# A change to a kernel

A Trainium2 kernel in raw Bass. Each change is traced through the code before it is run; then its result is given, and at the end why.

## The inputs

From the reference program:

~~~python
D_MODEL = 1024
BATCH = 1
SEQ = 512
DEPTH = 2
CTX_LEN = 256
GRID_W = 64
N_EVEN = (DEPTH + 1) // 2
N_ODD = DEPTH // 2
EPS = 1e-6
D_FOURIER = D_MODEL // 2
N_FOURIER_GROUPS = 4
FOURIER_GROUP_DIM = D_FOURIER // N_FOURIER_GROUPS
D_HYENA = D_MODEL // 2
HYENA_EMB_DIM = 33
HYENA_BANDS = (HYENA_EMB_DIM - 1) // 2
HYENA_FILTER_WIDTH = 64
HYENA_TARGET = 1e-2
HYENA_FAST_DECAY_PCT = 0.3
HYENA_SLOW_DECAY_PCT = 1.5
HYENA_MIN_DECAY = math.log(HYENA_TARGET) / HYENA_FAST_DECAY_PCT
HYENA_MAX_DECAY = math.log(HYENA_TARGET) / HYENA_SLOW_DECAY_PCT
MLA_HEADS = 16
Q_LORA_RANK = 256
KV_LORA_RANK = 128
QK_NOPE_DIM = 64
QK_ROPE_DIM = 32
V_HEAD_DIM = 64
QK_HEAD_DIM = QK_NOPE_DIM + QK_ROPE_DIM
ROPE_THETA = 10000.0
Q_BLOCK = 128
D_FF = 2816
N_MEM = 256
DA_HEADS = 4
DA_HEAD_DIM = 64
DA_V_DIM = 2 * DA_HEAD_DIM
DA_WIDTH = DA_HEADS * DA_V_DIM
HG_HEADS = 4
HG_DK = 128
HG_DV = 128
HG_WIDTH = HG_HEADS * HG_DV
HG_CHUNK = 64
HG_MIN_FORGET = 1e-20
MX_HEADS = 4
CONV_W = 3
def setup_inputs(seed=0):
    out = dict(first_inputs(seed))
    for name, value in second_inputs(seed + 1).items():
        if name != "x":
            out[name + "_2"] = value
    return out
def setup_inputs(seed=0):
    import zlib
    import numpy as np
    out = dict(_drawn_inputs(seed))
    spreads = {}
    factors = {'ctx': 3.252,
     'norm1': 7.996,
     'norm2': 33.733,
     'b_mod': 3.244,
     'ffn_conv_b': 64.0,
     'hy_conv_b': 8.0,
     'hy_filt_b1': 8.0,
     'hy_filt_b2': 8.0,
     'hy_filt_b3': 8.0,
     'hy_freq': 8.0,
     'mla_q_a_norm': 63.108,
     'mla_kv_a_norm': 64.0,
     'mla_q_norm': 58.258,
     'mla_k_norm': 64.0,
     'da_lambda_2': 3.129,
     'da_norm_g_2': 33.149,
     'hg_lb_fwd_2': 8.0,
     'hg_lb_bwd_2': 8.0,
     'hg_norm_g_2': 29.293,
     'conv_b_2': 6.651,
     'mem_2': 4.727,
     'w_mem_kv_2': 4.661}
    for name, (base, spread) in spreads.items():
        noise = np.random.default_rng([zlib.crc32(name.encode()), seed]).standard_normal(out[name].shape)
        drawn = base * np.exp(spread * noise) if base else spread * noise
        out[name] = __import__('jax').numpy.asarray(drawn.astype(out[name].dtype))
    for name, factor in factors.items():
        out[name] = (out[name] * factor).astype(out[name].dtype)
    return out
~~~

## The kernel

This version passes the check below. Parts that the changes do not touch are left out, as marked.

~~~python
import math
from contextlib import ExitStack
from functools import partial
from itertools import chain, count
import numpy as np
import concourse.bass as bass
from concourse import mybir
ALU = mybir.AluOpType
ACT = mybir.ActivationFunctionType
AX = mybir.AxisListType.X
F32 = mybir.dt.float32
F32R = mybir.dt.float32r
# ... lines 13 to 15 left out
S = 512
# ... lines 17 to 28 left out
FRONT = 3
# ... lines 30 to 53 left out
    def at(self, *key):
        if not Steps.counted:
            return self.sem, self.value.get(key, 0)
        return self.sem, self.value[key]
# ... lines 58 to 110 left out
        before = self.former[key]
# ... lines 112 to 146 left out
class Ring:
# ... lines 148 to 171 left out
    def ask(self, upto):
        while self.asked < min(upto, len(self.splits)):
            src, n = self.splits[self.asked]
            for key, tile in self.carried.get(self.asked, ()):
                if key[1] == 2 * FRONT:
# ... lines 177 to 188 left out
        at = self.beside.setdefault(self.n, [])
        if name not in at:
            at.append(name)
    def ap(self, r):
        src, parts, n = self.order[r]
        return self.tile[0:parts, self.slot[r], 0:n]
# ... lines 195 to 210 left out
        self.last, self.kt = units[-1][0], units[-1][2]
class Linear:
    def __init__(self, ring, name):
        self.ring, self.name, self.groups = ring, name, []
# ... lines 215 to 238 left out
def program(nc, dr, out):
    ctx = ExitStack()
    with ctx:
# ... lines 242 to 247 left out
        ringt = sb("ring", [128, SLOTS, SLOT])
# ... lines 249 to 259 left out
        T = sb("T", [128, NT, 512])
# ... lines 261 to 275 left out
        ring = Ring(ringt, [sem(f"ring{i}_landed") for i in range(SLOTS)])
# ... lines 277 to 283 left out
        sv = works["seven"]
# ... lines 285 to 291 left out
        def buf(off, *dims):
            n = 1
            for d in dims:
                n *= d
            assert off + n <= ARENA, (off, n)
            a = AR[:, off:off + n]
            if len(dims) == 2:
                a = a.rearrange("p (a b) -> p a b", a=dims[0])
            elif len(dims) == 3:
                a = a.rearrange("p (a b c) -> p a b c", a=dims[0], b=dims[1])
            return a
# ... lines 303 to 310 left out
        def ffn_plan(name, wname, dname, i, nst):
            sizes = [6, 6, 5, 5] if nst == 2 else [11, 11]
            L = Linear(ring, name)
            L.sizes, L.bounds, L.nst, L.i = sizes, [sum(sizes[:p]) for p in range(len(sizes) + 1)], nst, i
# ... lines 315 to 323 left out
        def seven_plan(name, wname, dname, i):
            L = Linear(ring, name)
            L.sizes, L.nst, L.i, L.slots = [3, 4, 5, 5, 5], 1, i, 10
            L.bounds = [sum(L.sizes[:p]) for p in range(len(L.sizes) + 1)]
            up, down = dr[wname][i], dr[dname][i]
            L.rows(up, 0, 2 * FRONT, 8, kind="up")
            L.unit, L.downs, L.down_last = {}, {}, []
            def made(kind, j, n, loads=()):
                p = L.unit[kind, j] = len(ring.splits)
                ring.splits.append((None, n))
                ring.made[p] = (L, kind, j)
                if loads:
                    ring.carried[p] = [((L.name, x), up[x]) for j_ in loads for x in (2 * j_, 2 * j_ + 1)]
            rows = [(x, n) for x in range(len(L.sizes)) for n in range(8)]
            def some(at, n):
                for _ in range(n):
                    x, row = rows.pop(0)
                    L.rows(down, row, row + 1, L.sizes[x], per=6, k0=L.bounds[x], kind=x)
                    L.downs.setdefault(at, []).append(L.groups[-1])
                    if row == 7:
                        L.down_last.append(L.groups[-1].last)
            after = dict(zip(range(4, 22), (2, 2, 2, 2, 2, 2, 2, 1, 1, 2, 2, 2, 1, 1, 1, 1, 1, 1)))
            for j in range(FRONT, FT + 1):
                if j < FT:
                    made("11", j, 512, range(j, j + 2) if j == FRONT else range(j + 1, min(j + 2, FT)))
                if j > FRONT:
                    made("3 12", j - 1, 1024)
                if j < FT:
                    made("1 2", j, 1024)
                else:
                    some("between", 1)
                if j > FRONT:
                    made("4 22", j - 1, 1024)
                some(j, after.get(j, 0))
            some("end", len(rows))
            return L
        L_in = Linear(ring, "fh_in").rows(dr["fh_w_in"], 0, 2, 8)
        L_in.rows(dr["fh_w_in"], 4, 16, 8).rows(dr["fh_w_in"], 2, 4, 8)
        L_out = Linear(ring, "fh_out").rows(dr["fh_w_out"], 0, 8, 8)
        L_ffn0 = ffn_plan("ffn0", "ffn_w_up", "ffn_w_down", 0, 2)
        L_a = Linear(ring, "mla_a").rows(dr["mla_w_a"], 0, 3, 8)
        L_o = Linear(ring, "mla_o").rows(dr["mla_w_o"], 0, 8, 8)
        L_ffn1 = ffn_plan("ffn1", "ffn_w_up", "ffn_w_down", 1, 1)
        L_tok, L_mq, L_hg, L_hv, L_mix, L_ffb = [], [], [], [], [], []
        for l_ in range(2):
            t_ = Linear(ring, f"tok{l_}")
            for c_ in range(3):
                t_.group(c_, chunk("w_in_tok", l_, c_))
            L_tok.append(t_)
            L_mq.append(Linear(ring, f"mq{l_}").rows(dr["w_in_feat"][l_], 12, 16, 8))
            L_hg.append(Linear(ring, f"hg{l_}").rows(dr["w_in_feat"][l_], 0, 12, 8))
            t_ = Linear(ring, f"hv{l_}")
            for c_ in (3, 4):
                t_.group(c_, chunk("w_in_tok", l_, c_))
            L_hv.append(t_)
            L_mix.append(Linear(ring, f"mix{l_}").crossed(dr["w_out"][l_], 2, 12, 6).rows(dr["w_out"][l_], 2, 8, 12, per=6))
# ... lines 380 to 387 stand in the diff
                return ring.ap(r), ring.landed(r)
            L, kind, j = ring.made[p]
            gate, val = raw_tiles(L, j)
            if kind == "11":
                return ring.ap(gate)[:, 0:512], ring.landed(gate)
# ... lines 393 to 399 stand in the diff
                return ring.frees(ring.place.get(p, 0), steps, "low", p)
            up = steps.up("low", p)
            L, kind, j = ring.made[p]
            if kind in ("3 12", "4 22"):
                ring.frees_too(raw_tiles(L, j)[kind == "4 22"], steps)
            return up
        def low_done(p):
            return (split.v if p in in_vector else split.g).at("low", p)
        def rest_v(dve, p):
            n = ring.splits[p][1]
            dve.wait_ge(*split.a.at("high", p))
            dve.tensor_tensor(WL[:, p % SPLITS, 0:n], unit_source(p)[0], WH[:, p % SPLITS, 0:n],
                              ALU.subtract).then_inc(*low_up(split.v, p))
        def cast_to(act, upto):
            while ring.cast <= min(upto, len(ring.splits) - 1):
                p = ring.cast
                ring.cast += 1
                n = ring.splits[p][1]
                src, ready = unit_source(p)
                act.wait_ge(*ready)
                if p >= SPLITS:
                    act.wait_ge(*split.pe.at("used", p - SPLITS))
                act.copy(WH[:, p % SPLITS, 0:n], src).then_inc(*split.a.up("high", p))
        def rest_to(pool, upto):
            while ring.rest <= min(upto, len(ring.splits) - 1):
                p = ring.rest
                ring.rest += 1
                if p in in_vector:
                    continue
                n = ring.splits[p][1]
                pool.wait_ge(*split.a.at("high", p))
                pool.tensor_tensor(WL[:, p % SPLITS, 0:n], unit_source(p)[0], WH[:, p % SPLITS, 0:n],
                                   ALU.subtract).then_inc(*low_up(split.g, p))
        def pair_pe(pe, L, ins, pair):
            last_of(pair_pieces_pe(pe, L, ins, pair))
        def pair_pieces_pe(pe, L, ins, pair):
            opened = []
            for g in pair:
                streams = ins(g)
                (p, k0, k1), = g.units
                assert ring.next() == p and (k0, k1) == (0, g.kt)
                opened.append((g, streams, [bank.take(L.name, g.key, i) for i in range(len(streams))], p))
            for k in range(pair[0].kt):
                c = slice(k * 128, k * 128 + 128)
                for g, streams, bs, p in opened:
                    if k == 0:
                        pe.wait_ge(*low_done(p))
                    for i, (get, N, ready) in enumerate(streams):
                        o = PS[bs[i]][:, 0:N]
                        if k == 0:
                            pe.wait_ge(*bank.free(L.name, g.key, i))
# ... lines 451 to 460 left out
        def unit_pe(pe, L, g, unit, streams, bs, order=None):
# ... lines 462 to 499 left out
        def linear_pe(pe, L, ins, beside=None, groups=None, front=0):
# ... lines 501 to 694 left out
        def first_sums_pe(pe, name, N, r):
            b = bank.take("sum", name)
            pe.wait_ge(*bank.free("sum", name))
            pe.wait_ge(*nm.v.at("first", name, 7))
            pe.matmul(PS[b][:, 0:N], ones[:, :], T[:, r, 0:N], True, True).then_inc(*nm.pe.up("total", name))
        def totals_pe(pe, sums, beside):
            b = bank.take("sum", sums[0])
            pe.wait_ge(*bank.free("sum", sums[0]))
# ... lines 703 to 721 left out
                pool.tensor_copy(T[:, acc, 0:N], src).then_inc(*nm.g.up("add", name, k))
            else:
                pool.wait_ge(*nm.g.at("add", name, k - 1))
                pool.tensor_tensor(T[:, acc, 0:N], T[:, acc, 0:N], src, ALU.add).then_inc(*nm.g.up("add", name, k))
# ... lines 726 to 730 left out
        def whole_pe(pe, name, N, at, shared=None):
# ... lines 732 to 739 left out
        def root_v(dve, name, N, DD, r, eps):
            dve.wait_ge(*nm.pe.at("total", name))
            dve.tensor_scalar(T[:, r, 0:N], ps("sum", name)[:, 0:N], 1.0 / DD, eps, ALU.mult,
                              ALU.add).then_inc(*bank.emptied(("sum", name), nm.v, "ms", name))
# ... lines 744 to 830 left out
        def norm_v(dve, name, sts, c0, n):
            q, w = sts[0], sum(x.N for x in sts) // 4
# ... lines 833 to 836 left out
        def norm_a(act, name, sts, c0, n):
            root_a(act, sts[0].name, sum(x.N for x in sts) // 4, 0)
# ... lines 839 to 852 left out
        def ln_pe(pe, q, done):
            name = q.name
            mean, first, second = (bank.take(x, name) for x in ("mean", "first", "sum"))
            for x in ("mean", "first", "sum"):
# ... lines 857 to 872 left out
        def spread_v(dve, q):
# ... lines 874 to 876 left out
            dve.scalar_tensor_tensor(t, ps("sum", q.name)[:, 0:128], 1.0 / D, T[:, 2, 0:128], ALU.mult,
                                     ALU.subtract).then_inc(*bank.emptied(("sum", q.name), nm.v))
# ... lines 879 to 1057 left out
        def turn_u_pe(pe, s):
            L, LT = LEN[s]
            pe.wait_ge(*lin.v.at("in end"))
# ... lines 1061 to 1066 left out
        def tables_pe(pe):
# ... lines 1068 to 1073 left out
            pe.wait_ge(*lin.a.at("in end"))
# ... lines 1075 to 1460 left out
        def ffn_pe(pe, L, ready, beside=None):
# ... lines 1462 to 1468 left out
        def ffn_a(act, L, cw, cb, val_conv, down_a, end=lambda: None, beside=iter(())):
            slots = 8 if L.nst == 2 else 12
            for x, g in enumerate(L.groups):
# ... lines 1472 to 1478 left out
                n, val = nn // 2, nn % 2
                if val == 0 or val_conv:
                    for s in range(L.nst):
                        N = (S, SC)[s]
                        d = T[:, 2 + n % 2, 0:N] if val else gate_tile(L, n, s, val_conv)
# ... lines 1484 to 1487 left out
                        conv_a(act, fw.a, (L.name, nn, s), d, ps(L.name, g.key, s)[:, 0:N], cw(1, n + FT * val),
                               cb(n + FT * val))
                cast_to(act, g.last + 3)
                for s in range(L.nst):
                    d = gate_tile(L, n, s, val_conv)
                    if val == 0:
# ... lines 1494 to 1501 left out
            end()
            cast_to(act, g.last + 3)
        def ffn_v(dve, L, cw, val_conv, down_v, beside=iter(())):
            for x, g in enumerate(L.groups):
# ... lines 1506 to 1511 left out
                n, val = nn // 2, nn % 2
                for s in range(L.nst):
                    N = (S, SC)[s]
                    key, d = (L.name, g.key, s), gate_tile(L, n, s, val_conv)
                    if val == 0:
# ... lines 1517 to 1529 left out
                for s in range(L.nst):
                    if val:
# ... lines 1532 to 1535 left out
        def ffn_g(pool, L, down_g, end=lambda: None):
# ... lines 1537 to 1540 left out
            end()
# ... lines 1542 to 1544 left out
        def ffn1_v(dve, L, beside=iter(())):
# ... lines 1546 to 1548 left out
        def ffn1_a(act, L, sums, beside=iter(())):
# ... lines 1550 to 1559 left out
        def last_ffn_a(act, L, q, cw, cb, val_conv, beside=iter(())):
# ... lines 1561 to 1926 left out
        def lat_sum_v(dve, i):
# ... lines 1928 to 1931 left out
            dve.reciprocal(s8[:, 5:6], s8[:, 5:6]).then_inc(*att.v.up("sum", i))
        def lat_scale_g(pool, i):
            pool.wait_ge(*att.v.at("sum", i))
# ... lines 1935 to 1992 left out
        def latent(heads, last_mod, front, turn, back, values, high, banks=lambda: None, end=lambda i: None):
# ... lines 1994 to 1999 left out
            for i in range(71):
# ... lines 2001 to 2013 left out
                end(i)
# ... lines 2015 to 2064 left out
        def latent_v(dve):
# ... lines 2066 to 2068 left out
            def end(i):
# ... lines 2070 to 2077 left out
            latent(lambda n: heads_v(dve, n), latent_mods_v(dve), Nothing(), Nothing(), back, values, high, end=end)
# ... lines 2079 to 2109 left out
        class Attention:
            def __init__(self, name, q, keys, vals, scale, o, wdt, P, PT, ready):
                self.name, self.q, self.keys, self.vals, self.scale, self.o = name, q, keys, vals, scale, o
                self.wdt, self.P, self.PT, self.ready = wdt, P, PT, ready
                self.nk = sum(x.shape[1] for x in keys(0)) // 128
# ... lines 2115 to 2204 left out
        def ln_a(act, q, between=lambda: None, casts=0):
            parts_a(act, q.name, [q], True)
            between()
            kept_a(act, q.name, [q], casts)
# ... lines 2209 to 2341 left out
        def mem_keys_pe(pe, l, between):
            for n in range(4):
                if n == 1:
                    between()
# ... lines 2346 to 2353 left out
        def mem_values_pe(pe, l, between):
            for k, _ in enumerate(mem_value_pieces_pe(pe, l, [bank.take("mv", l, t) for t in range(2)])):
                if k == 1:
                    between()
# ... lines 2358 to 2370 left out
        def mem_keys_a(act, l):
            for n in range(4):
                act.wait_ge(*mem.pe.at("mk", l, n))
                act.copy(mk[:, n, :], ps("mk", l, n)[:, 0:SC]).then_inc(*bank.emptied(("mk", l, n), mem.a, "mk", l, n))
# ... lines 2375 to 2564 left out
        def units_at(l, at):
            first, last = sum(HV_TILES[:at]), sum(HV_TILES[:at + 1])
# ... lines 2567 to 2592 left out
        def hv_v(dve, l, at):
# ... lines 2594 to 2598 left out
            for p in begun:
                rest_v(dve, p + 2)
# ... lines 2601 to 2802 left out
                m = pe.transpose(PS[b][:, t * 128:t * 128 + 128], MIX[k // 4][:, t, k % 4 * 128:k % 4 * 128 + 128],
                                 ident[:, :])
            m.then_inc(*trn.pe.up("mix", l, k))
        def mix_high_a(act, l, k):
            if k < 4:
                act.wait_ge(*hg.pe.at("far", l, 3, 1))
            elif k < 8:
                act.wait_ge(*hg.v.at("K", l, 5, 3))
                act.wait_ge(*hg.g.at("Q", l, 5, 3))
            else:
                act.wait_ge(*hg.v.at("mix", l, 3))
            act.wait_ge(*trn.pe.at("mix", l, k))
            act.copy(mixed(k)[0], ps("mix", l, k)[:, :]).then_inc(*trn.a.up("mix", l, k))
        def mix_low_v(dve, l, k):
            dve.wait_ge(*trn.a.at("mix", l, k))
            dve.tensor_tensor(mixed(k)[1], ps("mix", l, k)[:, :], mixed(k)[0],
                              ALU.subtract).then_inc(*bank.emptied(("mix", l, k), trn.v, "mix", l, k))
        def mix_pe(pe, l):
            L, streams = L_mix[l], [(mixed, S, lambda k: [trn.v.at("mix", l, k)])]
            two = [(g, [bank.take(L.name, g.key, 0)]) for g in L.groups[0:2]]
            for g, bs in two:
                unit_pe(pe, L, g, g.units[0], streams, bs, (4, 5, 0, 1, 2, 3))
            for k in range(8, 12):
                mix_turn_pe(pe, l, k)
            for g, bs in two:
                unit_pe(pe, L, g, g.units[1], streams, bs)
            if l == 0:
                ring.here("mem1")
            linear_pe(pe, L, lambda g: streams, groups=L.groups[2:])
        def mix_a(act, l, q):
            cast_to(act, L_mix[l].groups[0].units[0][0] + 2)
            for k in range(8, 12):
                mix_high_a(act, l, k)
            for g in L_mix[l].groups:
                cast_to(act, g.last + 2)
                ln_sums_a(act, q, g.key, lin.v.at("res", L_mix[l].name, g.key, 0))
            mean_a(act, q)
            cast_to(act, g.last + 3)
        def mix_v(dve, l, kept):
            for k in range(8, 12):
                mix_low_v(dve, l, k)
            for g in L_mix[l].groups:
                plus_v(dve, L_mix[l], g, g.key, True, kept)
        def mix_g(pool, l, q):
            rest_to(pool, L_mix[l].groups[0].units[0][0] + 2)
            for g in L_mix[l].groups:
                rest_to(pool, g.last + 2)
                ln_sums_g(pool, q, g.key, lin.v.at("res", L_mix[l].name, g.key, 0))
            ln_g(pool, q)
            rest_to(pool, g.last + 3)
        BLOCKS = X[:, :, :].rearrange("p a (h b) -> p (a h) b", h=2)
        RAWF = buf(6144, 4, 1024)
# ... lines 2855 to 2861 stand in the diff
                    dve.tensor_tensor(XL[k][:, :, :], raw_form(k, 0, 4).rearrange("p (a b) -> p a b", a=4), XH[k][:, :, :],
                                      ALU.subtract).then_inc(*sv.v.up("low forms", q.name, k))
                    return
                for f in (0, 2):
                    dve.tensor_tensor(XL[k + f // 2][:, :, :], raw_form(k, f, 2).rearrange("p (a b) -> p a b", a=2),
                                      XH[k][:, f:f + 2, :], ALU.subtract).then_inc(
                        *(sv.v.up("low forms", q.name, k) if f else sv.v.up()))
            for k in range(4):
                dve.wait_ge(*nm.a.at("kept", q.name, k + 4))
                b12, b21, b22 = BLOCKS[:, 2 * k + 1, :], BLOCKS[:, 2 * k + 8, :], BLOCKS[:, 2 * k + 9, :]
                dve.tensor_tensor(raw_form(k, F1, 2).rearrange("p (a b) -> p a b", a=2), BLOCKS[:, 2 * k:2 * k + 10:9, :],
                                  b12.unsqueeze(1).to_broadcast([128, 2, 256]), ALU.subtract).then_inc(*sv.v.up())
                dve.wait_ge(*sv.v.now())
                dve.scalar_tensor_tensor(raw_form(k, F2S), raw_form(k, F1), -1.0, b22, ALU.mult,
                                         ALU.subtract).then_inc(*sv.v.up())
                dve.wait_ge(*sv.v.now())
# ... lines 2878 to 2883 stand in the diff
            act.copy(XH[k][:, :, :].rearrange("p a b -> p (a b)"), raw_form(k, 0, 4)).then_inc(
                *sv.a.up("forms", q.name, k))
        def block_of(r, c):
            return lambda k: (HX[:, k + 4 * r, 0, c * 256:c * 256 + 256], HX[:, k + 4 * r, 1, c * 256:c * 256 + 256])
        def form_of(f):
            return lambda k: (XH[k][:, f, :], XL[k][:, f, :] if k < 3 else XL[3 + f // 2][:, f % 2, :])
        def product_pe(pe, p, at, out, x, ready=None, opens=None):
            for k in range(4):
                c = slice(at + k * 128, at + k * 128 + 128)
                high, low = WH[:, p % SPLITS, c], WL[:, p % SPLITS, c]
                xh, xl = x(k)
                if ready is not None:
                    for done in ready(k):
                        pe.wait_ge(*done)
                if k == 0 and opens == "whole bank":
                    pe.matmul(out[0], high, HX[:, 0, 0, :], True, False)
                else:
                    pe.matmul(out[1], high, xh, k == 0 and opens == "half", False)
                pe.matmul(out[1], high, xl, False, False)
                m = pe.matmul(out[1], low, xh, False, k == 3)
            return m
        def left(b):
            return PS[b][:, :], PS[b][:, 0:256]
        def right(b):
            return PS[b][:, :], PS[b][:, 256:512]
        def seven_pe(pe, L, q, ready):
            name = L.name
            def formed(k):
                return [sv.v.at("low forms", q.name, k)]
            def begin(kind, j):
                p = L.unit[kind, j]
                assert ring.next() == p
                pe.wait_ge(*low_done(p))
                return p
            def down(g):
                o = L.bounds[g.key[0]]
                streams = [(lambda k: hidden(L, o + k, 0), S, lambda k: [fw.v.at("low", name, o + k, 0)])]
                bs = [bank.take(name, g.key, 0)]
                for unit in g.units:
                    unit_pe(pe, L, g, unit, streams, bs)
            ups = [g for g in L.groups if g.key[0] == "up"]
            linear_pe(pe, L, lambda g: [(hx, S, ready)], groups=ups, front=2)
            bank.claim("gate", 3)
            bank.claim("val", 2)
            bank.claim("five", 1)
            A, B, C = {}, {}, {}
            for i in range(FRONT, FT + 1):
                j = i - 1
                if i < FT:
                    A[i], B[i] = bank.take_in("gate", "gate", name, i), bank.take_in("val", "val", name, i)
                    C[i] = bank.take_in("five", "five", name, i)
                    p = begin("11", i)
                    if i < FRONT + 2:
                        pe.wait_ge(*bank.free("val", name, i))
                        pe.matmul(PS[B[i]][:, :], WH[:, p % SPLITS, 0:128], HX[:, 0, 0, :], True, True)
                    pe.wait_ge(*bank.free("gate", name, i))
                    product_pe(pe, p, 0, left(A[i]), block_of(0, 0), None, "whole bank").then_inc(*split.pe.up("used", p))
                if j >= FRONT:
# ... lines 2942 to 2953 left out
                else:
                    for g in L.downs["between"]:
                        down(g)
                if j >= FRONT:
# ... lines 2958 to 2961 left out
                for g in L.downs.get(i, ()):
                    down(g)
            for pool in ("five", "val", "gate"):
                bank.release(pool)
            for g in L.downs["end"]:
                down(g)
        def gate_bank(L, i):
            return ps("gate", L.name, i)
        def val_bank(L, i):
            return ps("val", L.name, i)
        def five(i):
            return T[:, 6, i % 2 * 256:i % 2 * 256 + 256]
        def seven_a(act, L, cw, cb, qf, q):
            name = L.name
            def high(n):
# ... lines 2977 to 2980 left out
                src = T[:, n % 2, :] if n < FRONT else gate_bank(L, n)[:, :]
# ... lines 2982 to 2990 left out
            def center(n, val):
                g = L.groups[2 * n + val]
# ... lines 2993 to 2995 left out
                conv_a(act, fw.a, (name, 2 * n + val, 0), T[:, 2 * val + n % 2, :], ps(name, g.key, 0)[:, :],
                       cw(1, n + FT * val), cb(n + FT * val))
# ... lines 2998 to 3001 left out
            form_a(act, qf, 0)
            form_a(act, qf, 1)
            cast_to(act, first + 3)
            form_a(act, qf, 2)
            form_a(act, qf, 3)
# ... lines 3007 to 3010 left out
            for n in range(1, FRONT):
# ... lines 3012 to 3016 left out
            for i in range(FRONT, FT + 1):
# ... lines 3018 to 3020 left out
                if i < FT:
                    act.wait_ge(*used("11", i))
                    if i >= FRONT + 2:
                        act.wait_ge(*bank.free("val", name, i))
# ... lines 3025 to 3027 left out
                if j >= FRONT:
# ... lines 3029 to 3031 left out
                if i < FT:
                    act.wait_ge(*sv.pe.at("product 5", name, i))
                    if i >= FRONT + 2:
                        act.wait_ge(*sv.v.at("five both", name, i - 2))
                    act.copy(five(i), ps("five", name, i)[:, 0:256]).then_inc(
                        *bank.emptied(("five", name, i), sv.a, "copy 5", name, i))
                    act.wait_ge(*used("1 2", i))
                    act.copy(gate_bank(L, i)[:, 256:512], val_bank(L, i)[:, 256:512]).then_inc(
                        *sv.a.up("copy 2", name, i))
                    cast_to(act, L.unit["1 2", i] + 3)
                else:
                    for g in L.downs["between"]:
                        down(g)
                if j >= FRONT:
                    act.wait_ge(*sv.pe.at("product 3", name, j))
                    act.wait_ge(*fw.v.at("low", name, j - 2, 0))
                    conv_a(act, fw.a, (name, 2 * j, 0), T[:, j % 2, :], gate_bank(L, j)[:, :], cw(1, j), cb(j))
                    cast_to(act, L.unit["4 22", j] + 3)
                    act.wait_ge(*used("4 22", j))
                    act.wait_ge(*sv.v.at("five both", name, j))
                    conv_a(act, fw.a, (name, 2 * j + 1, 0), T[:, 2 + j % 2, :], val_bank(L, j)[:, :], cw(1, FT + j),
                           cb(FT + j))
                    act.wait_ge(*fw.v.at("conv", name, 2 * j, 0))
                    act.activation(gate_bank(L, j)[:, :], T[:, j % 2, :], ACT.Silu).then_inc(
                        *fw.a.up("silu", name, j, 0))
                for g in L.downs.get(i, ()):
                    down(g)
            high(FT - 1)
            for g in L.downs["end"]:
                cast_to(act, g.last + 2)
                if is_final(L, g):
                    ln_sums_a(act, q, g.key[1], lin.v.at("res", name, g.key, 0))
            mean_a(act, q)
            cast_to(act, g.last + 3)
        def seven_v(dve, L, cw, qf, down_v):
            name = L.name
            def taps(n, val, src, key, d):
                dve.wait_ge(*fw.a.at("conv", name, 2 * n + val, 0))
                dve.scalar_tensor_tensor(d[:, 1:S], src[:, 0:S - 1], cw(0, FT * val + n), d[:, 1:S], ALU.mult,
                                         ALU.add).then_inc(*fw.v.up())
                dve.wait_ge(*fw.v.now())
                up = fw.v.up("conv", name, 2 * n + val, 0) if key is None else bank.emptied(
                    key, fw.v, "conv", name, 2 * n + val, 0)
                dve.scalar_tensor_tensor(d[:, 0:S - 1], src[:, 1:S], cw(2, FT * val + n), d[:, 0:S - 1], ALU.mult,
                                         ALU.add).then_inc(*up)
            def low(n):
                hi, lo = hidden(L, n, 0)
                dve.wait_ge(*fw.a.at("high", name, n, 0))
                if n < FRONT:
                    dve.tensor_tensor(lo, T[:, n % 2, :], hi, ALU.subtract).then_inc(*fw.v.up("low", name, n, 0))
                else:
                    dve.tensor_tensor(lo, gate_bank(L, n)[:, :], hi, ALU.subtract).then_inc(
                        *bank.emptied(("gate", name, n), fw.v, "low", name, n, 0))
# ... lines 3085 to 3095 stand in the diff
                dve.wait_ge(*low_done(L.unit["11", j]))
# ... lines 3097 to 3106 stand in the diff
                    taps(n, val, ps(*key), key, T[:, 2 * val + n % 2, :])
# ... lines 3108 to 3114 stand in the diff
                    *fw.v.up("gated", name, n, 0))
                if 1 <= n < FRONT - 1:
                    low(n - 1)
            for i in range(FRONT, FT + 1):
                j = i - 1
                if FRONT < i < FT:
                    rest_v(dve, L.unit["1 2", i])
                low(i - 2)
                if j >= FRONT:
                    dve.wait_ge(*sv.a.at("copy 3", name, j))
                    dve.wait_ge(*sv.a.at("copy 5", name, j))
                    dve.tensor_tensor(val_bank(L, j)[:, 256:512], val_bank(L, j)[:, 256:512], five(j), ALU.add).then_inc(
                        *sv.v.up("five both", name, j))
                if FRONT < i < FT:
                    sums_3_4(i)
                if FRONT + 1 < i + 1 < FT:
                    sums_1_2(i + 1)
                if i < FT:
                    dve.wait_ge(*sv.a.at("copy 2", name, i))
                    dve.wait_ge(*sv.a.at("copy 5", name, i))
                    dve.tensor_tensor(gate_bank(L, i)[:, 256:512], gate_bank(L, i)[:, 256:512], five(i),
                                      ALU.add).then_inc(*sv.v.up("five right", name, i))
                else:
                    for g in L.downs["between"]:
                        down_v(dve, L, g)
                if j >= FRONT:
                    taps(j, 0, gate_bank(L, j), None, T[:, j % 2, :])
                    taps(j, 1, val_bank(L, j), ("val", name, j), T[:, 2 + j % 2, :])
                    dve.wait_ge(*fw.v.now())
                    dve.wait_ge(*fw.a.at("silu", name, j, 0))
                    dve.scalar_tensor_tensor(gate_bank(L, j)[:, :], T[:, 2 + j % 2, :], -1.0, gate_bank(L, j)[:, :],
                                             ALU.mult, ALU.mult).then_inc(*fw.v.up("gated", name, j, 0))
# ... lines 3147 to 3153 stand in the diff
                rest_to(pool, g.last + 2)
                if is_final(L, g):
                    ln_sums_g(pool, q, g.key[1], lin.v.at("res", L.name, g.key, 0))
            ln_g(pool, q)
            rest_to(pool, g.last + 3)
        def ffb_v(dve, l, kept):
            def down(dve, L, g):
                plus_v(dve, L, g, g.key[1], g.key[0] == 0, kept)
            seven_v(dve, L_ffb[l], lambda j, n: col("conv_w_2", 132 * l + 44 * j + n), ln_1[l], down)
        def ffb_a(act, l):
            seven_a(act, L_ffb[l], lambda j, n: col("conv_w_2", 132 * l + 44 * j + n),
                    lambda n: col("conv_b_2", 44 * l + n), ln_1[l], ln_2[l])
        ln_in = ln_stream("ln_in", "ln_in_g_2", "ln_in_b_2", 0)
        ln_1 = [ln_stream(f"ln1_{l}", "ln1_g_2", "ln1_b_2", 8 * l) for l in range(2)]
        ln_2 = [ln_stream(f"ln2_{l}", "ln2_g_2", "ln2_b_2", 8 * l) for l in range(2)]
        ins_of = [ln_in, ln_2[0]]
        def tensor(pe):
            pe.wait_ge(*lds["ident"])
            pe.wait_ge(*st0.g.at("ones"))
            side = adaln_pe(pe, range(0, 4))
            next(side)
            next(side)
            for s, name in enumerate(("n0x", "n0c")):
                first_sums_pe(pe, name, (S, SC)[s], s)
            next(side)
            ring.ask(2)
            last_of(side)
            ring.ask(SPLITS)
            ring.here("inputs")
            in_pe(pe, beside_each(filter_pe(pe), asked_pe("in", 4), columns_pe("in", 4, 1)))
            side = adaln_pe(pe, MIXER_CHUNKS, True)
            mixer_pe(pe, side)
            out_pe(pe)
            sts = mod_streams("n1", 0, 3, "norm2")
            ffn_pe(pe, L_ffn0, lambda s: parts_done("n1", sts, s), beside_each(asked_pe("late", 0), columns_pe("ffn0", 1, 1)))
            norm_pe(pe, ["n2x", "n2c"], 16)
            low_rank_pe(pe)
            latent_pe(pe)
            mla_out_pe(pe)
            ring.here("mem0")
            sts = mod_streams("n3", 1, 3, "norm2")[0:1]
            ffn_pe(pe, L_ffn1, lambda s: parts_done("n3", sts, s))
            ln_pe(pe, ln_in, lin.v.at("res", L_ffn1.name, L_ffn1.groups[-1].key, 0))
            mem_keys_pe(pe, 0, lambda: whole_pe(pe, ln_in.name, S, 0))
            for l in range(2):
                ready = parts_done(ins_of[l].name, [ins_of[l]], 0, True)
                tok_pe(pe, l, ready)
                bank.claim("ds", 4)
                bank.claim("mq", 2)
                diff(lambda stage, i: da_pe(pe, l, stage, i), mem_pe(pe, l, ready), (4, 3, 0), PIECES[l])
                bank.release("ds")
# ... lines 3205 to 3216 left out
                ln_pe(pe, ln_1[l], lin.v.at("res", L_mix[l].name, 7, 0))
                if l == 0:
                    mem_keys_pe(pe, 1, lambda: whole_pe(pe, ln_1[0].name, S, 0))
                else:
                    whole_pe(pe, ln_1[1].name, S, 0)
                ready1 = parts_done(ln_1[l].name, [ln_1[l]], 0, True)
                seven_pe(pe, L_ffb[l], ln_1[l], ready1)
                ln_pe(pe, ln_2[l], lin.v.at("res", L_ffb[l].name, L_ffb[l].groups[-1].key, 0))
# ... lines 3225 to 3227 left out
        def vector(dve):
            dve.wait_ge(*lds["pv"])
            for l in range(2):
                b = pv[:, PCOLS["conv_b_2"] + 44 * l + FT + FRONT:PCOLS["conv_b_2"] + 44 * l + 2 * FT]
# ... lines 3232 to 3247 left out
            lin.v.mark("in end")
# ... lines 3249 to 3264 left out
            for l in range(2):
# ... lines 3266 to 3275 left out
                ln_v(dve, ln_1[l])
                ffb_v(dve, l, ln_1[l].name)
                if l == 0:
                    ln_v(dve, ln_2[l])
            spread_v(dve, ln_2[1])
            dve.wait_ge(*nm.pe.at("whole", ln_2[1].name))
            for k in range(8):
                dve.wait_ge(*(nm.v if k < OFF else nm.g).at("off", ln_2[1].name, k))
                up = nm.v.up("last", k) if k < 7 else bank.emptied(("whole", ln_2[1].name), nm.v, "last", k)
                dve.scalar_tensor_tensor(X[:, k, :], X[:, k, :], col("ln2_g_2", 8 + k), ps("whole", ln_2[1].name)[:, :],
                                         ALU.mult, ALU.mult).then_inc(*up)
        def scalar(act):
            act.wait_ge(*lds["pv"])
            act.wait_ge(*st0.g.at("zero"))
            act.activation(cs[:, :, 0], pv[:, PCOLS["c"]:PCOLS["c"] + 8], ACT.Silu).then_inc(*mod.a.up())
            act.activation(cs[:, :, 1], pv[:, PCOLS["c_ctx"]:PCOLS["c_ctx"] + 8], ACT.Silu).then_inc(*mod.a.up("cond"))
            act.wait_ge(*lds["x"])
            first_sums_a(act, "n0x", lambda k: X[:, k, :], S, 0)
            act.wait_ge(*lds["cx"])
            act.wait_ge(*nm.v.at("first", "n0x", 7))
            first_sums_a(act, "n0c", lambda k: CX[:, k, :], SC, 1)
            sts = mod_streams("n0", 0, 0, "norm1")
            side = adaln_a(act, range(0, 4))
            next(side)
            next(side)
            for q in sts:
                root_a(act, q.name, q.N, q.r)
            next(side)
            cast_to(act, 1)
            last_of(side)
            parts_a(act, "n0", sts)
            cast_to(act, SPLITS - 1)
            in_a(act, beside_each(filter_a(act), cond_a(act, "in", 5)))
            lin.a.mark("in end")
            side = adaln_a(act, MIXER_CHUNKS)
            mixer_a(act, side)
            out_a(act)
            norm_a(act, "n1", mod_streams("n1", 0, 3, "norm2"), 10, 2)
            ffn1_a(act, L_ffn0, ["n2x", "n2c"], cond_a(act, "late", 1))
            norm_a(act, "n2", mod_streams("n2", 1, 0, "norm1"), 16, 2)
            low_rank_a(act)
            latent_a(act)
            mla_out_a(act)
            norm_a(act, "n3", mod_streams("n3", 1, 3, "norm2")[0:1], 22, 2)
            last_ffn_a(act, L_ffn1, ln_in, lambda j, n: col("ffn_conv_w", 66 + 22 * j + n),
                       lambda n: col("ffn_conv_b", 22 + n), False)
            ln_a(act, ln_in, lambda: mem_keys_a(act, 0))
            for l in range(2):
                tok_a(act, l)
                diff(lambda stage, i: da_a(act, l, stage, i), mem_a(act, l), (4, 3, 1), filled(l))
                A = mem_attention(l)
                memory(lambda stage, i: (Nothing(), exp_a, turn_a, Nothing())[stage](act, A, i), recur_casts_a(act, l))
                recur_in_a(act, l)
                recurrence(lambda at: hv_a(act, l, at), lambda h: equal_a(act, l, h), lambda lev, h: level_a(act, l, lev, h),
# ... lines 3330 to 3336 stand in the diff
            for k in range(8):
                act.wait_ge(*nm.v.at("last", k))
                act.activation(X[:, k, :], X[:, k, :], ACT.Identity, bias=col("ln2_b_2", 8 + k)).then_inc(
                    *nm.a.up("last", k))
        def gpsimd(pool):
            pool.memset(cs[:, :, :], 0.0).then_inc(*st0.g.up("zero"))
            pool.memset(ones[:, :], 1.0).then_inc(*st0.g.up("ones"))
            rest_to(pool, 1)
            parts_g(pool, "n0", mod_streams("n0", 0, 0, "norm1"))
            rest_to(pool, SPLITS - 1)
            in_g(pool)
            mixer_g(pool)
            out_g(pool)
            parts_g(pool, "n1", mod_streams("n1", 0, 3, "norm2"))
            ffn1_g(pool, L_ffn0, ["n2x", "n2c"])
            parts_g(pool, "n2", mod_streams("n2", 1, 0, "norm1"))
            low_rank_g(pool)
            latent_g(pool)
            mla_out_g(pool)
            parts_g(pool, "n3", mod_streams("n3", 1, 3, "norm2")[0:1])
            last_ffn_g(pool, L_ffn1, ln_in)
            for l in range(2):
                tok_g(pool, l)
                for g in L_mq[l].groups:
                    rest_to(pool, g.last + 2)
                rest_to(pool, g.last + 3)
                recur_in_g(pool, l)
                none_ = Nothing()
                recurrence(none_, none_, lambda lev, h: level_g(pool, l, lev, h), none_, none_, lambda h: iter(()), none_)
                mix_g(pool, l, ln_1[l])
                seven_g(pool, L_ffb[l], ln_1[l], ln_2[l])
        def sync(sp):
            sp.dma_start(pv[:, :], dr["pv"]).then_inc(*lds["pv"])
            sp.dma_start(ident[:, :], dr["ident"]).then_inc(*lds["ident"])
            sp.dma_start(X[:, :, :], dr["xT"]).then_inc(*lds["x"])
            sp.dma_start(CX[:, :, :], dr["ctxT"]).then_inc(*lds["cx"])
            sp.dma_start(buf(20480, 640).bitcast(I32), dr["masks"]).then_inc(*lds["masks"])
            for r in range(len(ring.order) + 1):
                for name in ring.beside.get(r, ()):
                    if name == "inputs":
                        sp.dma_start(rows[:, :], dr["rows"]).then_inc(*lds["rows"])
                        sp.dma_start(sm[:, 64:68].bitcast(I32), dr["pos"]).then_inc(*lds["pos"])
                        sp.dma_start(sm[:, 68:76], dr["invf2"]).then_inc(*lds["invf"])
                        sp.dma_start(zin[0:33, :], dr["zT"]).then_inc(*lds["z"])
                        sp.dma_start(wf[0:64, :], dr["filt_w"]).then_inc(*lds["fw"])
                        sp.dma_start(tabs, dr["rope1f"].rearrange("p (a b) -> p a b", a=4)).then_inc(*lds["rope"])
                    elif name == "cond in":
                        sp.wait_ge(*nm.a.at("high", "n0", 15))
                        sp.wait_ge(*nm.v.at("low", "n0", 14))
                        sp.wait_ge(*nm.g.at("low", "n0", 15))
                        sp.dma_start(cond["in"], dr["cond"].rearrange("p (a b) -> p a b", a=2)).then_inc(*lds["cond in"])
                    elif name == "cond late":
# ... lines 3389 to 3446 left out
    for L in (S, SC):
# ... lines 3448 to 3461 left out
    for s_, L in enumerate((S, SC)):
# ... lines 3463 to 3557 left out
~~~

## The check

Each version is built for the chip and then run in the instruction-level simulator with its race detector on. The run must end, and the outputs must be finite and agree with the reference within bounds. A version can fail by a data race, a semaphore race, a deadlock, NaN or inf, wrong values, a read of memory that it has not written, or a refusal by the build. The simulator fills memory that was never written with NaN and refuses most reads of bytes that still belong to an earlier tile.

## Change 1, to the kernel above

~~~diff
--- before.py
+++ after.py
@@ -380,8 +380,12 @@
             L_ffb.append(seven_plan(f"ffb{l_}", "w_up", "w_down", l_))
         in_vector = {p + 2 for t_ in L_hv for g_ in t_.groups for p, _, _ in g_.units}
         in_vector |= {p for p, (_, kind, _) in ring.made.items() if kind == "1 2"}
+        in_vector |= {g_.last for t_ in L_ffb for g_ in (*t_.groups[3:5], *t_.groups[-8:])}
         def raw_tiles(L, j):
             return ring.named.get((L.name, 2 * j), 0), ring.named.get((L.name, 2 * j + 1), 0)
+        early_sums = buf(5120, 2, 512)
+        def sums_at(j):
+            return early_sums if j == FRONT + 1 else T[:, 4:6, :]
         def unit_source(p):
             if p not in ring.made:
                 r = ring.place.get(p, 0)
@@ -393,7 +397,7 @@
             if kind == "3 12":
                 return ring.ap(gate), sv.v.at("sum 4", L.name, j)
             if kind == "1 2":
-                return T[:, 4:6, :].rearrange("p a b -> p (a b)"), sv.v.at("sum 2", L.name, j)
+                return sums_at(j).rearrange("p a b -> p (a b)"), sv.v.at("sum 2", L.name, j)
             return ring.ap(val), sv.v.at("sum 4", L.name, j)
         def low_up(steps, p):
             if p not in ring.made:
@@ -2855,7 +2859,7 @@
         F1, F3, F2S, F4 = range(4)
         def raw_form(k, f, n=1):
             return RAWF[:, k, f * 256:(f + n) * 256]
-        def forms_v(dve, q):
+        def forms_v(dve, q, between):
             def low(k):
                 dve.wait_ge(*sv.a.at("forms", q.name, k))
                 if k < 3:
@@ -2878,6 +2882,8 @@
                 dve.scalar_tensor_tensor(raw_form(k, F4), raw_form(k, F2S), -1.0, b21, ALU.mult,
                                          ALU.subtract).then_inc(*sv.v.up("forms", q.name, k))
             for k in range(4):
+                if k == 2:
+                    between()
                 low(k)
         def form_a(act, q, k):
             act.wait_ge(*sv.v.at("forms", q.name, k))
@@ -3085,11 +3091,12 @@
             def sums_1_2(j):
                 gate, val = raw_tiles(L, j)
                 dve.wait_ge(*ring.landed(val))
-                dve.tensor_tensor(T[:, 4, :], ring.ap(val)[:, 0:512], ring.ap(val)[:, 512:1024], ALU.add).then_inc(
+                one, two = sums_at(j)[:, 0, :], sums_at(j)[:, 1, :]
+                dve.tensor_tensor(one, ring.ap(val)[:, 0:512], ring.ap(val)[:, 512:1024], ALU.add).then_inc(
                     *sv.v.up("sum 1", name, j))
                 dve.wait_ge(*ring.landed(gate))
                 dve.wait_ge(*sv.v.at("sum 1", name, j))
-                dve.tensor_tensor(T[:, 5, :], T[:, 4, :], ring.ap(gate)[:, 0:512], ALU.add).then_inc(
+                dve.tensor_tensor(two, one, ring.ap(gate)[:, 0:512], ALU.add).then_inc(
                     *sv.v.up("sum 2", name, j))
             def sums_3_4(j):
                 gate, val = raw_tiles(L, j)
@@ -3097,10 +3104,11 @@
                 dve.tensor_tensor(ring.ap(gate)[:, 0:512], ring.ap(gate)[:, 0:512], ring.ap(val)[:, 0:512],
                                   ALU.add).then_inc(*sv.v.up("sum 3", name, j))
                 dve.wait_ge(*sv.v.at("sum 3", name, j))
-                dve.tensor_tensor(ring.ap(val)[:, 0:512], T[:, 5, :], ring.ap(gate)[:, 512:1024],
+                dve.tensor_tensor(ring.ap(val)[:, 0:512], sums_at(j)[:, 1, :], ring.ap(gate)[:, 512:1024],
                                   ALU.add).then_inc(*sv.v.up("sum 4", name, j))
             sums_1_2(FRONT)
-            forms_v(dve, qf)
+            forms_v(dve, qf, lambda: (rest_v(dve, L.groups[3].last), rest_v(dve, L.groups[4].last)))
+            sums_1_2(FRONT + 1)
             for n in range(FRONT):
                 for val in range(2):
                     key = (name, ("up", 2 * n + val), 0)
@@ -3108,7 +3116,6 @@
                     if n == FRONT - 1 and not val:
                         rest_v(dve, L.unit["1 2", FRONT])
                         sums_3_4(FRONT)
-                        sums_1_2(FRONT + 1)
                 dve.wait_ge(*fw.v.now())
                 dve.wait_ge(*fw.a.at("silu", name, n, 0))
                 dve.tensor_tensor(T[:, n % 2, :], T[:, n % 2, :], T[:, 2 + n % 2, :], ALU.mult).then_inc(
@@ -3147,7 +3154,10 @@
                 for g in L.downs.get(i, ()):
                     down_v(dve, L, g)
             low(FT - 1)
-            for g in L.downs["end"]:
+            end = L.downs["end"]
+            for x, g in enumerate(end):
+                if 3 <= x + 2 < len(end):
+                    rest_v(dve, end[x + 2].last)
                 down_v(dve, L, g)
         def seven_g(pool, L, qf, q):
             for g in L.downs["end"]:
@@ -3330,7 +3340,7 @@
                            lambda h: far_a(act, l, h), lambda h: recur_out_a(act, l, h),
                            lambda h: finish_a(act, l, h), lambda k: mix_high_a(act, l, k))
                 mix_a(act, l, ln_1[l])
-                ln_a(act, ln_1[l], (lambda: mem_keys_a(act, 1)) if l == 0 else lambda: None)
+                ln_a(act, ln_1[l], (lambda: mem_keys_a(act, 1)) if l == 0 else lambda: None, l)
                 ffb_a(act, l)
                 if l == 0:
                     ln_a(act, ln_2[l], lambda: mem_values_a(act, 1))
~~~

### Trace

1. The hunks in order.
- `in_vector` gains `g_.last` of `L_ffb` groups 3 and 4 and of the last eight. Touches `WL`, `split.v`, `split.g` and ring frees.
- `early_sums = buf(5120, 2, 512)`, arena words 5120 to 6143; `sums_at(j)` returns it for j = 4 and `T[:, 4:6, :]` otherwise.
- `unit_source` for "1 2" reads `sums_at(j)`.
- `forms_v` gets `between`, called before `low(2)`.
- `sums_1_2` and `sums_3_4` use `sums_at(j)`.
- `sums_1_2(FRONT + 1)` moves ahead of the `taps` loop; the two `rest_v` calls go into `between`.
- The end loop of `seven_v` calls `rest_v` for `end[x + 2]`.
- `ln_a(ln_1[l])` gets `casts = l`.

2. Does every unit in the new set get exactly one low part? `L.rows(up, 0, 2 * FRONT, 8, kind="up")` gives groups 0 to 5, so groups 3 and 4 are up tiles 3 and 4, each named once in the lambda. Down rows number 5 × 8 = 40. `after` sums to 14 + 2 + 6 + 6 = 28, "between" takes 1, so "end" holds 11. `groups[-8:]` is `end[3]` to `end[10]`. The loop fires for 3 <= x + 2 < 11, x = 1 to 8, that is `end[3]` to `end[10]`. The sets are equal. With per=6 and at most 5 tiles, a down group is a single unit, so `last` is that unit.

3. Who waits for those low parts? `low_done(p)` picks `split.v` when `p in in_vector`, and `rest_to` skips the same p. `low_up(split.v, p)` also frees the raw tile under the vector's step, the path the hv units already take. `rest_v` waits for `split.a.at("high", p)`, and that cast waits for `split.pe.at("used", p - SPLITS)`, so the old `WL` slot has been consumed before it is overwritten. VectorE reads two SBUF tensors over all partitions, which is legal.

4. Can the end loop hang? At x = 1 the vector waits for the cast of `end[3]`. ScalarE issues `cast_to(act, g.last + 2)` at x = 1, after at most the sums of `end[0]`, whose residual `down_v` the vector has already issued. Middle, x = 5: the cast of `end[7]` comes after the sums of `end[4]`, again already served. Last, x = 8: `end[10]` is cast at ScalarE's x = 8 after the sums of `end[7]`. The PE frees it needs belong to units several places earlier. PE reaches `end[x+2]` only after these casts and rests. No cycle appears here.

5. Can `between` hang? Let first be the unit of up group 0. ScalarE runs form 0, form 1, `cast_to(act, first + 3)`, form 2, form 3. All four "forms" increments come from the loop in `forms_v` that precedes every `low`. So `rest_v(first + 3)` is served without `low(2)`. For first + 4 the cast lies in left-out lines 3007 to 3010, inside `center`, or later. A hang would need ScalarE to await a `taps` result before that cast. Up groups 0 to 2 take their low parts from GpSimd: `mix_g` ends with `rest_to(pool, g.last + 3)`, which covers first to first + 2, and `mix_a` casts as far. PE can therefore finish groups 0 to 2 without the vector's `taps`, and free a split slot. The placing of the cast of first + 4 itself is not printed. The lookahead of 3 used elsewhere would put it at `center(0, 1)`, before a result of `taps` for that half can be needed; this remains a residue of doubt.

6. `low(2)` is delayed behind `rest_v`. Does the cast of first + 4 need it? The forms feed only `product_pe`, and `seven_pe` runs all `ups` in `linear_pe` first. So no.

7. Does the early `sums_1_2(4)` wait for a tile that cannot land? It needs tiles 8 and 9. `made("11", 3, ...)` carries `range(3, 5)`, so tiles 6, 7, 8, 9 are loaded together behind up tiles 0 to 5. Tile 9 is the tenth. With a cyclic ring, its former tile would be up 4 or earlier for any ring of at least five slots. Up 0 to 2 are freed by GpSimd, up 3 and 4 by the vector in `between`, issued before this wait. `SLOTS` and the slot choice are left out, but nothing printed makes it wait for `taps`.

8. Are the sums of j = 4 safe in the new buffer? Write of `one`, wait on "sum 1", write of `two`, then "sum 2". The cast of "1 2", 4 awaits "sum 2"; the `rest_v` at i = 4 awaits that cast; `sums_3_4(4)` at i = 4 reads `sums_at(4)[:, 1, :]` after waiting for "sum 3", a later count on `sv.v` that includes "sum 2". The Trainium skill says that a same-engine read after write needs a semaphore, and these waits supply it.

9. Is `T[:, 4:6, :]` still intact for j = 3? Its readers are the ScalarE cast, `rest_v(L.unit["1 2", FRONT])` and `sums_3_4(FRONT)`. The next writer is `sums_1_2(5)` at i = 4, behind `rest_v` of "1 2", 3, which waited for the cast. The early call would have overwritten T, and the separate buffer prevents that.

10. Who else owns words 5120 to 6143? `RAWF` starts at 6144, so it begins exactly past the new buffer. `L.slots = 10` beside `RAWF`'s end at 10240 suggests hidden slots of 1024 words, with slot 5 on the new buffer; `hidden` itself is left out. On that reading the first writer is the high part of n = 5, after "gated" 5, issued by the vector at i = 6. All readers of the early sums were finished at i = 4: `rest_v` waited for ScalarE's cast, and the vector's own reads precede on its semaphore chain. The forms are read for the whole of seven, so they could not share a hidden slot either.

11. Earlier owners: mix operands have been read once every `plus_v` of `mix_v` has waited for its product, which precedes `ffb_v`. Memory data needed by `mem_values` after seven cannot lie in a hidden slot. The placement lines are not printed, so this rests on the slot reading.

12. `casts = 1` for l = 1: `ln_a` already passes the count to `kept_a`. It would advance the cast past first + 2 to first + 3, needing an earlier unit that PE uses. The later `cast_to(act, first + 3)` then does nothing, since `ring.cast` is shared. Layer 0 keeps 0.

13. Weighing: counts match, each low part has one producer, and the waits are met in order. The riskiest new access is the write of `early_sums`, closed against its reuse by `rest_v` at i = 4 and the "gated" wait. A hang at the cast of first + 4 or an unseen arena owner are the remaining ways to fail. The forecast is a pass.

Verdict before the run: it passes the check (chance of passing: 77 in 100).

### Result

The version passed the check. It also gave the right result on a Trainium2 chip.

## Why change 1 passed

A near version failed with a data race:

~~~text
RaceCondition: Single-core race (core 0)
READ(ring) without proper synchronization with prior op WRITE(ring) that updates ring3_landed to 800, but this READ only waited on ring3_landed >= 784. The prior op is SDMA packets on HWDGE queue of SP (qSPDynamicHW) engines 0,1,2,3,4,5,6,7,8,9,10,11,12,13,14,15 (#469 on engine 0).
Prior Instruction I-963 :  SP DMACopy wait:S[split_gpsimd]>=324 out=[dt.float32@ring_set+3072:[[9216, 128], [1, 1024]]] in=[dt.float32@in_w_in_tok_set+2621440:[[1024, 128], [1, 1024]]] queue=qSPDynamicHW mode=Copy oob_is_err=True cce_op=AluOpType.bypass single_packet=False ant_dge_precooked=True  update:S[ring3_landed]+=16
[cut]
~~~

From that version to this one:

~~~diff
--- before.py
+++ after.py
@@ -3157,5 +3157,5 @@
             end = L.downs["end"]
             for x, g in enumerate(end):
-                if x + 2 < len(end):
+                if 3 <= x + 2 < len(end):
                     rest_v(dve, end[x + 2].last)
                 down_v(dve, L, g)
~~~

The easiest place to break was the rule that each split unit has exactly one engine making its low part. `rest_to` skips a unit only when `p in in_vector`. The new set holds `t_.groups[-8:]`, which with eleven groups in `end` is `end[3]` to `end[10]`. The guard `3 <= x + 2 < len(end)` makes `rest_v` serve exactly those eight, at x = 1 to 8.

The near version's `x + 2 < len(end)` also fires at x = 0, for `end[2]`, which is outside `in_vector`. GpSimd then still makes that low part, and its step releases the ring slot through `ring.frees`. I-963, an SP load of `in_w_in_tok_set` into ring offset 3072, waited for `S[split_gpsimd]>=324` and raised `ring3_landed` to 800. The flagged READ had waited only for 784, one load of 16 earlier. Likely that READ is the extra `rest_v` taking `unit_source(p)[0]` out of the slot already being refilled; the message does not name the reader. The next load waits for GpSimd's step and not for the vector's extra read.

The deciding rule comes from the code: the step that frees the raw tile must be ordered after every read of it. The message shows the breach. For the other hunks, `rest_v` of "1 2" and the separate `early_sums` keep the j = 3 sums in `T[:, 4:6, :]` intact.

The trace in hindsight. The forecast was right. Step 2 decided it: 28 + 1 rows are placed before the end, 40 - 29 = 11 remain, x = 1 to 8 serves `end[3]` to `end[10]`, and "The sets are equal". Step 3 tied that set to `low_done`, `rest_to` and the freeing of the raw tile. The closing step ranked `early_sums` as riskiest, while the near version broke at the end loop. Steps 5, 7, 10, 11 and 12 rested on left-out lines or guesses: where first + 4 is cast, `SLOTS`, the layout behind `hidden`, the earlier arena owners, and `kept_a`. The pass settles in the simulator that the cast of first + 4 does not hang and that no unseen owner of arena words 5120 to 6143 collides; the separate chip run gave the right result.

To carry over. When low parts move from GpSimd to the vector engine, list the units in `in_vector` and the units for which `rest_v` is called, first and last trip included. The two lists must be equal, because each split unit has exactly one engine making its low part, and for a unit with its own ring slot that engine also frees the slot.
